# A change to a kernel

A Trainium2 kernel in raw Bass. Each change is traced through the code before it is run; then its result is given, and at the end why.

## The inputs

From the reference program:

~~~python
D_MODEL = 1024
BATCH = 1
SEQ = 512
DEPTH = 2
CHUNK = 64
QBLOCK = 128
EPS = 1e-6
ADA_STD = 0.2
D_FF = 4 * D_MODEL
MIX_A = D_MODEL // 2
POOL_WINDOWS = (2, 4, 8, 16)
POOL_GROUPS = len(POOL_WINDOWS)
POOL_CH = MIX_A // POOL_GROUPS
MIX_B = D_MODEL - MIX_A
SSM_GROUP = 16
SSM_GROUPS = MIX_B // SSM_GROUP
SSM_STATE = 64
DT_MIN = 1e-3
DT_MAX = 1e-1
HEAD_DIM = 64
C_HEADS = (D_MODEL // 2) // HEAD_DIM
D_HEADS = (D_MODEL // 2) // HEAD_DIM
C_W = C_HEADS * HEAD_DIM
D_W = D_HEADS * HEAD_DIM
IDX_HEADS = 8
IDX_DIM = 64
IDX_SCALE = (IDX_HEADS ** -0.5) * (IDX_DIM ** -0.5)
TOPK_MAX = 256
IN_CD_WIDTHS = (C_W, C_W, C_W, IDX_HEADS * IDX_DIM, IDX_DIM, IDX_HEADS, D_W, D_W, D_W)
IN_CD = sum(IN_CD_WIDTHS)
N_EVEN = (DEPTH + 1) // 2
N_ODD = DEPTH // 2
kernel_name = "hybrid_pool_s5_dsa_stickbreak_trunk"
_drawn_inputs = setup_inputs
def setup_inputs(seed: int = 0) -> dict:
    key = jax.random.key(seed)
    ks = jax.random.split(key, 26)
    f32 = jnp.float32
    nrm = lambda k, shape, s: jax.random.normal(k, shape, f32) * s
    D = D_MODEL
    G, P, C = SSM_GROUPS, SSM_STATE, SSM_GROUP
    return {
        "x": nrm(ks[0], (BATCH, SEQ, D), 1.0),
        "c": nrm(ks[1], (BATCH, D), 1.0),
        "norm_g": 1.0 + nrm(ks[2], (DEPTH, 2, D), 0.1),
        "ada_w": nrm(ks[3], (DEPTH, 2, D, 3 * D), ADA_STD * D ** -0.5),
        "ada_b": nrm(ks[4], (DEPTH, 2, 3 * D), 0.01),
        "mlp_w1": nrm(ks[5], (DEPTH, D, D_FF), D ** -0.5),
        "mlp_w2": nrm(ks[6], (DEPTH, D_FF, D), D_FF ** -0.5),
        "ab_w_in": nrm(ks[7], (N_EVEN, D, MIX_A + MIX_B), D ** -0.5),
        "ab_w_out": nrm(ks[8], (N_EVEN, MIX_A + MIX_B, D), (MIX_A + MIX_B) ** -0.5),
        "pool_w": nrm(ks[9], (N_EVEN, POOL_GROUPS, POOL_CH, POOL_CH), POOL_CH ** -0.5),
        "pool_scale": 1.0 + nrm(ks[10], (N_EVEN, MIX_A), 0.1),
        "ssm_lam_re": -0.5 + nrm(ks[11], (N_EVEN, G, P), 0.01),
        "ssm_lam_im": jnp.pi * jnp.arange(P, dtype=f32) + nrm(ks[12], (N_EVEN, G, P), 0.01),
        "ssm_log_dt": jax.random.uniform(ks[13], (N_EVEN, G), f32, math.log(DT_MIN), math.log(DT_MAX)),
        "ssm_b_re": nrm(ks[14], (N_EVEN, G, P, C), (2 * C) ** -0.5),
        "ssm_b_im": nrm(ks[15], (N_EVEN, G, P, C), (2 * C) ** -0.5),
        "ssm_c_re": nrm(ks[16], (N_EVEN, G, C, P), (2 * P) ** -0.5),
        "ssm_c_im": nrm(ks[17], (N_EVEN, G, C, P), (2 * P) ** -0.5),
        "ssm_d": nrm(ks[18], (N_EVEN, MIX_B), 1.0),
        "glu_w": nrm(ks[19], (N_EVEN, MIX_B, MIX_B), MIX_B ** -0.5),
        "glu_b": nrm(ks[20], (N_EVEN, MIX_B), 0.01),
        "cd_w_in": nrm(ks[21], (N_ODD, D, IN_CD), D ** -0.5),
        "cd_w_out": nrm(ks[22], (N_ODD, C_W + D_W, D), (C_W + D_W) ** -0.5),
        "final_g": 1.0 + nrm(ks[23], (D,), 0.1),
    }
def setup_inputs(seed=0):
    import zlib
    import numpy as np
    out = dict(_drawn_inputs(seed))
    spreads = {}
    factors = {'ssm_lam_re': 64.0,
     'ssm_b_re': 3.076,
     'ssm_b_im': 3.373,
     'ssm_c_re': 3.248,
     'ssm_c_im': 3.056,
     'glu_b': 25.979}
    for name, (base, spread) in spreads.items():
        noise = np.random.default_rng([zlib.crc32(name.encode()), seed]).standard_normal(out[name].shape)
        drawn = base * np.exp(spread * noise) if base else spread * noise
        out[name] = __import__('jax').numpy.asarray(drawn.astype(out[name].dtype))
    for name, factor in factors.items():
        out[name] = (out[name] * factor).astype(out[name].dtype)
    return out
~~~

## The kernel

This version passes the check below. Parts that the changes do not touch are left out, as marked.

~~~python
import math
import concourse.bass as bass
from concourse import mybir
ALU = mybir.AluOpType
ACT = mybir.ActivationFunctionType
F32 = mybir.dt.float32
F32R = mybir.dt.float32r
I32 = mybir.dt.int32
AX_X = mybir.AxisListType.X
P = 128
D = 1024
L = 512
KC = D // P
NB = L // P
FF = 4 * D
SLOT = 256
QUARTERS = 4
QT = FF // QUARTERS // P
EPS = 1e-6
CHUNK = 64
HALF = D // 2
G, S, C = 32, 64, 16
RUN = P // C
NRUN = L // RUN
GT = G // 2
WINDOWS = (2, 4, 8, 16)
PAD = 16
H, HD = 8, 64
TOPK = 128
IDX_SCALE = (8 ** -0.5) * (64 ** -0.5)
SLOPES = [2.0 ** (-8.0 * (h + 1) / H) for h in range(H)]
UNSEEN = -1.0e30
TAKEN = -3.0e38
FAR = 1.0e30
ADA_Q = 3 * D // 4
ADA_RING = 3
ADA_FIRST = 10
def trunk(nc, x, c, norm_g, ada_w, ada_b, mlp_w1, mlp_w2, ab_w_in, ab_w_out, pool_w, pool_scale,
          ssm_lam_re, ssm_lam_im, ssm_log_dt, ssm_b_re, ssm_b_im, ssm_c_re, ssm_c_im, ssm_d,
          glu_w, glu_b, cd_w_in, cd_w_out, final_g, out):
    cursor = [(nc.sbuf_base + 63) // 64 * 64]
    def place(name, shape, dt=F32, offset=None):
        size = 4 * math.prod(shape[1:])
        if offset is None:
            offset = cursor[0]
            cursor[0] += (size + 31) // 32 * 32
        return nc.alloc_sbuf_tensor_at(name, shape, dt, offset=offset)
    xT = place("xT", [P, KC, L])
    h_at = cursor[0]
# ... lines 50 to 57 left out
    ada_acc = place("ada_acc", [P, ADA_Q])
# ... lines 59 to 62 left out
    mods = place("mods", [P, 4, 24])
# ... lines 64 to 70 left out
    ada_acc_b = place("ada_acc_b", [P, ADA_Q], F32, offset=work_b_at)
# ... lines 72 to 75 left out
    def lay(at, name, shape, dt=F32):
        t = place(name, shape, dt, offset=at[0])
        at[0] += (4 * math.prod(shape[1:]) + 31) // 32 * 32
        return t
    ada_first = place("ada_first", [P, ADA_FIRST, ADA_Q], F32, offset=w_at)
    at = [h_at]
# ... lines 82 to 90 left out
    at = [arena]
# ... lines 92 to 96 left out
    g_ni = lay(at, "g_ni", [P, GT, RUN + 1, C])
    toep = lay(at, "toep", [P, G, P])
# ... lines 99 to 102 left out
    u_run = lay(at, "u_run", [P, G, NRUN])
    rot_c = lay(at, "rot_c", [P, GT, NRUN])
    rot_s = lay(at, "rot_s", [P, GT, NRUN])
    assert at[0] <= nc.sbuf_usable_end, (at[0], nc.sbuf_usable_end)
    at = [f_at]
    ub = lay(at, "ub", [P, 4, RUN, NRUN])
    kr = place("kr", [2 * C, GT, P], F32, offset=at[0])
    ua = lay(at, "ua", [P, 4, L + PAD])
    at = [f_at]
    b_re = lay(at, "b_re", [P, GT, NRUN])
    b_im = lay(at, "b_im", [P, GT, NRUN])
    y_act = place("y_act", [P, 4, L], F32, offset=f_at)
    at = [e_at]
    s_re = lay(at, "s_re", [P, GT, NRUN])
    s_im = lay(at, "s_im", [P, GT, NRUN])
    s_t1 = lay(at, "s_t1", [P, GT, NRUN])
    s_t2 = lay(at, "s_t2", [P, GT, NRUN])
    sq_x = place("sq_x", [P, 4, L], F32, offset=e_at + 8192)
    f_tmp = place("f_tmp", [P, GT, RUN, C], F32, offset=e_at)
    y_run = place("y_run", [P, G, NRUN], F32, offset=e_at)
    at = [e_at]
# ... lines 124 to 128 left out
    at = [u_at]
# ... lines 130 to 136 left out
    at = [u_at + 8192]
# ... lines 138 to 143 left out
    at = [arena]
# ... lines 145 to 148 left out
    at = [arena]
# ... lines 150 to 161 left out
    at = [idx_at]
# ... lines 163 to 170 left out
    def probs(step, i):
        if step % 2:
            return probs_b[:, p_at[i]:p_at[i] + (i + 1) * P]
        return work[i][:, 0:(i + 1) * P]
    y_out = place("y_out", [P, NB, D], F32, offset=arena)
    psum = nc.alloc_psum_tensor("psum", [P, 8 * L], F32)
    bank = [psum[:, i * L:(i + 1) * L] for i in range(8)]
    u_dram = nc.dram_tensor("u_scratch", (HALF, L), F32, kind="Internal").ap()
    y_dram = nc.dram_tensor("y_scratch", (HALF, L), F32, kind="Internal").ap()
    def sem(name):
        return nc.alloc_semaphore(name)
    def cols(w, c0, n=SLOT):
        return w.rearrange("(k p) n -> p k n", p=P)[:, :, c0:c0 + n]
    slots = []
    AB_IN = len(slots)
    slots += [cols(ab_w_in[0], c0) for c0 in (HALF, HALF + SLOT, 0, SLOT)]
    GLU = len(slots)
    slots += [glu_w[0].rearrange("(k p) n -> p k n", p=P)]
    AB_OUT = len(slots)
    slots += [cols(ab_w_out[0], c0) for c0 in range(0, D, SLOT)]
    MLP = [len(slots)]
    slots += [None] * (8 * QUARTERS)
    CD_IN = len(slots)
    CD = dict(qc=0, kc=512, vc=1024, qi=1536, ki=2048, wi=2112, qd=2120, kd=2632, vd=3144)
# ... lines 195 to 197 left out
        for half in range(1 if name == "ki" else 2):
            cd_slots.append((name, half))
            slots.append(None if name == "ki" else cols(cd_w_in[0], CD[name] + half * SLOT))
    KI = CD_IN + cd_slots.index(("ki", 0))
    CD_OUT = len(slots)
# ... lines 203 to 205 left out
    NSLOT = len(slots)
# ... lines 207 to 216 left out
    first_tile, drains = [], []
# ... lines 218 to 228 left out
    tile_done = sem("tile_done")
# ... lines 230 to 242 left out
    ada_used = sem("ada_used")
    ada_used_pe = sem("ada_used_pe")
    ada_sum = sem("ada_sum")
    mods_part = sem("mods_part")
# ... lines 247 to 278 left out
    u_out = sem("u_out")
# ... lines 280 to 283 left out
    x_squared = sem("x_squared")
    sq_ready = sem("sq_ready")
    u_in = sem("u_in")
    ua_pad = sem("ua_pad")
    ua_ready = sem("ua_ready")
    pooled = sem("pooled")
    pool_ps = sem("pool_ps")
    pool_free = sem("pool_free")
    inj_ps = sem("inj_ps")
    states = sem("states")
    y_ps = sem("y_ps")
    y_copied = sem("y_copied")
    y_out_s = sem("y_out_s")
    y_in = sem("y_in")
    gelu_hi = sem("gelu_hi")
    gelu_lo = sem("gelu_lo")
    gate_act = sem("gate_act")
    cat_mid = sem("cat_mid")
    cat_hi = sem("cat_hi")
    cat_ready = sem("cat_ready")
# ... lines 304 to 334 left out
    def w1_src(layer, q, i):
        return mlp_w1[layer].rearrange("(k p) n -> p k n", p=P)[
            :, :, bass.ds(q * (FF // QUARTERS) + i * SLOT, SLOT)]
    def w2_src(layer, q, i):
        v = mlp_w2[layer].rearrange("(k p) n -> p k n", p=P)
        return v[:, bass.ds(q * QT, QT), i * SLOT:(i + 1) * SLOT]
    ADA_STEPS = 8 * 4
    ADA_EARLY = 8 * 3
    ADA_PE = 8
    def ada_src(a, qt, k):
        return ada_w[a // 2, a % 2, k * P:(k + 1) * P, bass.ds(qt * ADA_Q, ADA_Q)]
    block = nc.Block()
    block.__enter__()
    @block.sync
    def _(sp):
        def rows(v):
            return v.rearrange("(r c) -> r c", c=P)
# ... lines 352 to 356 left out
        def load(n, src, q=None):
            if n >= 2:
                sp.wait_ge(lo_ready, n - 1 + (0 if q is None else 8 * q))
            dst = raw[n % 2][:, :, :]
            if n == GLU:
                dst = dst.rearrange("p a b -> p (a b)").rearrange("p (k n) -> p k n", k=4)
            sp.dma_start(dst, src).then_inc(raw_in[n % 2], 16)
        def load_ada(e):
            u = e // 8
# ... lines 366 to 377 left out
        def more_ada(count):
            for _ in range(count):
                load_ada(ada_next[0])
                ada_next[0] += 1
# ... lines 382 to 411 left out
        def quarter(layer, q):
            n0 = MLP[layer]
            for i in range(8):
                load(n0 + i, w1_src(layer, q, i) if i < 4 else w2_src(layer, q, i - 4), q)
                if layer == 0:
                    for e in (2 * i, 2 * i + 1):
                        sp.wait_ge(ada_used, 2 * ADA_STEPS - ADA_PE - 16 + e + 1 + 16 * q)
                        sp.dma_start(ada_l1_ring[:, e, :], ada_src(2 + e // 8, q, e % 8))\
                          .then_inc(ada_l1[i], 16)
# ... lines 421 to 439 left out
        def own(ins):
            pool_n[0] += 1
            ins.then_inc(pool_own, 1)
        def settle():
            pool.wait_ge(pool_own, pool_n[0])
# ... lines 445 to 454 left out
        def square_tile(k, wait):
            wait()
            if squares[0]:
                pool.wait_ge(sumsq_ready, squares[0])
            if k == 0:
                ins = pool.tensor_tensor(sumsq[:, :], xT[:, k, :], xT[:, k, :], ALU.mult)
            else:
                own(pool.tensor_tensor(work[3][:, 0:L], xT[:, k, :], xT[:, k, :], ALU.mult))
                settle()
                ins = pool.tensor_tensor(sumsq[:, :], sumsq[:, :], work[3][:, 0:L], ALU.add)
            ins.then_inc(sumsq_ready, 1)
            squares[0] += 1
        pool.wait_ge(powers, 1)
        pool.wait_ge(c_ready, 1)
        def bc(c_t):
            return c_t[:, :, :].unsqueeze(2).to_broadcast([P, GT, RUN + 1, C])
        def bp(p_t):
            return p_t[:, :, :].unsqueeze(3).to_broadcast([P, GT, RUN + 1, C])
        def tt(o, a, b, op):
            own(pool.tensor_tensor(o, a, b, op))
            settle()
# ... lines 476 to 483 left out
        def normalise():
            norms[0] += 1
            pool.wait_ge(rstd_ready, norms[0])
            for k in range(KC):
                if k >= 2:
                    pool.wait_ge(h_ready, 8 * (norms[0] - 1) + k - 1)
                pool.tensor_tensor(work[k % 2][:, 0:L], xT[:, k, :], rstd[:, :], ALU.mult)\
                    .then_inc(xn_ready, 1)
# ... lines 492 to 536 left out
        def mlp(layer):
            with pool.Fori(0, QUARTERS) as q:
                quarter(layer, q)
            squares[0] += 8 * QUARTERS
            pool_n[0] += 7 * QUARTERS
# ... lines 542 to 546 left out
        own(pool.affine_select(out=tri[:, :], in_=tri[:, :], compare_op=ALU.is_ge, fill=0.0,
                               base=0, pattern=[[-1, P]], channel_multiplier=1))
# ... lines 549 to 551 left out
        def keep_causal(buf, j, signal):
            v = buf[:, z_at[j]:z_at[j] + P]
            ins = pool.affine_select(out=v, in_=v, compare_op=ALU.is_gt, fill=0.0, base=0,
                                     pattern=[[1, P]], channel_multiplier=-1)
            ins.then_inc(signal, 1)
# ... lines 557 to 571 left out
    def _(act):
        def own(ins):
            act_n[0] += 1
            ins.then_inc(act_own, 1)
        def settle():
            act.wait_ge(act_own, act_n[0])
        def rows(v):
            return v.rearrange("(r c) -> r c", c=P)
# ... lines 580 to 592 left out
        def prep(n, q=None):
            m, over = n, 0
            if q is not None:
                over = q
            act.wait_ge(raw_in[n % 2], landed[n] + 64 * over)
            if n >= 2:
                act.wait_ge(tile_done, first_tile[n - 1] + 16 * over)
            w = 2 * HD + 8 if n == KI else SLOT
            act.activation(w_hi[n % 2][:, :, 0:w], raw[n % 2][:, :, 0:w], ACT.Copy).then_inc(hi_ready, 1)
        act.wait_ge(params, 1)
        act.activation(sm[:, 0, :], pb[:, 56:72], ACT.Exp).then_inc(setup_act, 1)
# ... lines 604 to 615 left out
        def norm_rstd():
            norms[0] += 1
            act.wait_ge(norm_sum, norms[0])
            own(act.activation(rstd[:, :], bank[6], ACT.Ln, scale=1.0 / D, bias=eps_t[:, 0:1]))
            settle()
            act.activation(rstd[:, :], rstd[:, :], ACT.Exp, scale=-0.5).then_inc(rstd_ready, 1)
        def modulate(a):
            act.wait_ge(mods_ready, a + 1)
            for k in range(KC):
                act.wait_ge(xn_ready, 8 * a + k + 1)
                act.activation(h_hi[:, k, :], work[k % 2][:, 0:L], ACT.Identity,
                               scale=mods[:, a, 8 + k:9 + k], bias=mods[:, a, k:k + 1]).then_inc(hh_ready, 1)
        norm_rstd()
        for i in range(8):
            act.wait_ge(mats_ps, i + 1)
            dst = (e_re, e_im)[i // 4][:, (i % 4) * 4:(i % 4) * 4 + 4, :]
            act.activation(dst.rearrange("p t n -> p (t n)"), bank[4 + i % 2], ACT.Copy).then_inc(mats_out, 1)
        for i in range(8, 12):
            act.wait_ge(mats_ps, i + 1)
            t = (i - 8) * 4
            act.activation(kr[:, t:t + 4, :].rearrange("p t n -> p (t n)"), bank[4 + i % 2][0:2 * C, :],
                           ACT.Copy).then_inc(mats_out, 1)
        act.wait_ge(ada_used_pe, ADA_PE)
        act.wait_ge(ada_used, ADA_EARLY - ADA_PE)
        prep(0)
        modulate(0)
        def copy_tile(t, dst, src=None, **kw):
            act.wait_ge(tile_done, t + 1)
            act.activation(dst, bank[t % 4] if src is None else src, ACT.Copy, **kw).then_inc(act_drain, 1)
        def u_by_runs():
            act.wait_ge(u_out, 16 * 4)
            act.wait_ge(rot_ready, 1)
            for m in range(RUN):
                j = RUN - 1 - m
                act.dma_start(u_run[m * C:(m + 1) * C, :, :],
                              u_dram.rearrange("(g c) t -> c g t", c=C)[:, :, j * NRUN:(j + 1) * NRUN])\
                   .then_inc(u_in, 16)
        for n in range(AB_IN, GLU):
# ... lines 654 to 656 left out
            for r in range(2):
                t = first_tile[n] + r
                if n < AB_IN + 2:
                    ct = 2 * (n - AB_IN) + r
                    copy_tile(t, ub[:, ct, :, :], bank[t % 4].rearrange("p (k j) -> p j k", j=RUN))
                    act.wait_ge(act_drain, drains[t][1])
                    act.dma_start(u_dram[ct * P:(ct + 1) * P, :],
                                  ub[:, ct, :, :].rearrange("p j k -> p (j k)")).then_inc(u_out, 16)
                else:
                    act.wait_ge(toep_in, 16 * 2 * RUN)
                    copy_tile(t, ua[:, 2 * (n - AB_IN - 2) + r, PAD:])
        for half in range(2):
            for b in (2 * half, 2 * half + 1):
                act.wait_ge(y_ps, b + 1)
                dst = y_run[:, :, :].rearrange("p (t g) k -> p g t k", g=2)[:, b % 2, half * 8:half * 8 + 8, :]
                act.activation(dst, bank[b].rearrange("p (t k) -> p t k", k=NRUN), ACT.Copy)\
                   .then_inc(y_copied, 1)
            act.wait_ge(y_copied, 2 * half + 2)
            g0 = half * G // 2
            for i in range(RUN):
                act.dma_start(
                    y_dram.rearrange("(g c) t -> c g t", c=C)[:, g0:g0 + G // 2, i * NRUN:(i + 1) * NRUN],
                    y_run[i * C:(i + 1) * C, g0:g0 + G // 2, :]).then_inc(y_out_s, 16)
        act.wait_ge(y_out_s, 16 * 2 * RUN)
        for ct in range(4):
            act.dma_start(y_t[:, ct, :], y_dram[ct * P:(ct + 1) * P, :]).then_inc(y_in, 16)
        prep(AB_OUT)
        for g in range(4):
            act.wait_ge(pool_ps, g + 1)
            act.activation(h_hi[:, g, :], bank[4 + g], ACT.Identity, scale=pb[:, 16 + g:17 + g])\
               .then_inc(cat_hi, 1)
        act.wait_ge(y_in, 16 * 4)
        for ct in range(4):
            own(act.activation(y_act[:, ct, :], y_t[:, ct, :], ACT.Gelu_apprx_tanh))
            settle()
            act.activation(yg_hi[:, ct, :], y_act[:, ct, :], ACT.Copy).then_inc(gelu_hi, 1)
        for m in range(4):
            t = first_tile[GLU] + m
            act.wait_ge(tile_done, t + 1)
            act.activation(gate_t[:, m, :], bank[t % 4], ACT.Sigmoid, bias=pb[:, 20 + m:21 + m])\
               .then_inc(act_drain, 1)
        for m in range(4):
            act.wait_ge(cat_mid, m + 1)
            act.activation(h_hi[:, 4 + m, :], cat_f[:, m, :], ACT.Copy).then_inc(cat_hi, 1)
        for n in range(AB_OUT, MLP[0]):
            prep(n + 1)
        norm_rstd()
        modulate(1)
        def quarter(layer, q, last=False):
            n0, t0 = MLP[layer], first_tile[MLP[layer]]
            a0 = 32 * layer
            for i in range(8):
                if not (last and i == 7):
                    prep(n0 + i + 1, q)
                if i < 4:
                    for r in range(2):
                        t = 2 * i + r
                        act.wait_ge(tile_done, t0 + t + 1 + 16 * q)
                        if t >= 2:
                            act.wait_ge(a_ready, a0 + t - 1 + 8 * q)
# ... lines 717 to 725 left out
        def index_relu():
            cnt = 0
            for i in range(1, NB):
                for h in range(8):
                    act.wait_ge(idx_ps, cnt + 1)
                    if cnt >= 2:
                        act.wait_ge(idx_acc, cnt - 1)
                    act.activation(work[cnt % 2][:, 0:(i + 1) * P], bank[4 + cnt % 4][:, 0:(i + 1) * P],
                                   ACT.Relu).then_inc(idx_rel, 1)
                    cnt += 1
        for j, (name, half) in enumerate(cd_slots):
# ... lines 737 to 753 left out
        def out_hi(pair):
            for tile, b, signal in ((pair, 7, oc_ps), (4 + pair, 6, o_ps)):
                act.wait_ge(signal, 2 * pair + 2)
                act.activation(h_hi[:, tile, :], bank[b], ACT.Copy).then_inc(cat_hi, 1)
        act.wait_ge(tile_done, first_tile[CD_OUT])
        for step in range(H + 1):
            if step < H:
# ... lines 761 to 765 left out
                for j in range(NB):
                    act.wait_ge(z_ps, NB * step + j + 1)
                    act.activation(z[:, z_at[j]:z_at[j] + (NB - j) * P], bank[j % 2][:, 0:(NB - j) * P],
                                   ACT.Copy).then_inc(z_copied, 1)
            if step >= 1:
                for i in range(NB):
# ... lines 772 to 774 left out
                    act.activation(pT[:, 0:i + 1, i * P:(i + 1) * P],
                                   bank[4 + i % 2][:, 0:(i + 1) * P].rearrange("p (j q) -> p j q", q=P),
                                   ACT.Copy).then_inc(t_copied, 1)
            if step >= 3 and step % 2 == 1:
                out_hi((step - 3) // 2)
# ... lines 780 to 804 left out
        for k in range(KC):
            act.wait_ge(fin_ps, k + 1)
            act.activation(y_out[:, :, k * P:(k + 1) * P], bank[k % 4].rearrange("p (t n) -> p t n", n=P),
                           ACT.Copy).then_inc(fin_copied, 1)
    @block.vector
    def _(dve):
        def own(ins):
            dve_n[0] += 1
            ins.then_inc(dve_own, 1)
        def settle():
            dve.wait_ge(dve_own, dve_n[0])
        def tt(o, a, b, op):
            own(dve.tensor_tensor(o, a, b, op))
            settle()
        def ts(o, a, s1, s2, op0, op1=ALU.bypass):
            own(dve.tensor_scalar(o, a, s1, s2, op0, op1))
            settle()
        def stt(o, a, s1, b, op0, op1):
            own(dve.scalar_tensor_tensor(out=o, in0=a, scalar=s1, in1=b, op0=op0, op1=op1))
            settle()
        ada_e = [ADA_PE]
        def ada_step():
            e = ada_e[0]
            ada_e[0] += 1
            k = e % 8
            if e < ADA_EARLY:
                buf, at_, signal = ada_first, e % ADA_FIRST, ada_in0
                dve.wait_ge(signal[at_], 16 * (e // ADA_FIRST + 1))
            else:
                buf, at_, signal = ada_ring, (e - ADA_EARLY) % ADA_RING, ada_in
                dve.wait_ge(signal[at_], 16 * ((e - ADA_EARLY) // ADA_RING + 1))
            acc = ada_acc_b if e // 8 == 2 else ada_acc
            if k == 0:
                ins = dve.tensor_scalar(acc[:, :], buf[:, at_, :], pb[:, 0:1], None, ALU.mult)
            else:
                dve.wait_ge(ada_used, e - ADA_PE)
                ins = dve.scalar_tensor_tensor(out=acc[:, :], in0=buf[:, at_, :], scalar=pb[:, k:k + 1],
                                               in1=acc[:, :], op0=ALU.mult, op1=ALU.add)
            ins.then_inc(ada_used, 1)
        def ada_steps(count):
            for _ in range(count):
                ada_step()
# ... lines 847 to 864 left out
        DT, LRDT, TH, RED, MAG, MAG8, SIN, SINH, COS, AR, AI, DEN, RD, X1, X2, ZR, ZI, K_, CU, SU, \
            RC, RS = (0, 1, 2, 3, 4, 5, 6, 7, 8, 9, 10, 11, 12, 13, 14, 15, 16, 17, 18, 19, 20, 21)
        def v(i):
            return sm[:, i, :]
        lr, li = pb[:, 24:40], pb[:, 40:56]
        M, A, SB = ALU.mult, ALU.add, ALU.subtract
# ... lines 871 to 928 left out
        settle()
        dve.sem_inc(c_ready, 1)
        def ada_collect_early():
            n = 6 * ADA_EARLY // 8
            dve.wait_ge(ada_sum, ADA_EARLY // 8)
            dve.tensor_tensor(mods[:, 0, 0:n], bank[7][:, 0:n], pa[:, 32:32 + n], A)\
               .then_inc(mods_part, ADA_EARLY // 8)
        def ada_collect(u):
            a, qt = u // 4, u % 4
            dve.wait_ge(ada_sum, u + 1)
            dve.tensor_tensor(mods[:, a, qt * 6:qt * 6 + 6], bank[7][:, 0:6],
                              pa[:, 32 + a * 24 + qt * 6:32 + a * 24 + qt * 6 + 6], A)\
               .then_inc(mods_part, 1)
        def ada_scale(a, parts):
            dve.wait_ge(mods_part, parts)
            dve.scalar_tensor_tensor(out=mods[:, a, 8:16], in0=mods[:, a, 8:16], scalar=1.0,
                                     in1=pa[:, a * 8:a * 8 + 8], op0=A, op1=M).then_inc(mods_ready, 1)
            dve.wait_ge(mods_ready, a + 1)
        def ada_gate(a, parts):
            dve.wait_ge(mods_part, parts)
            own(dve.tensor_scalar(mods[:, a, 16:24], mods[:, a, 16:24], 1.0, None, A))
            settle()
# ... lines 951 to 966 left out
        def fb(b):
            return b[:, :, :].unsqueeze(2).to_broadcast([P, GT, RUN, C])
        def fp(p):
            return p[:, :, 0:RUN].unsqueeze(3).to_broadcast([P, GT, RUN, C])
# ... lines 971 to 981 left out
        ada_scale(0, 3)
        def prep(n, q=None):
            dve.wait_ge(hi_ready, n + 1 + (0 if q is None else 8 * q))
            w = 2 * HD + 8 if n == KI else SLOT
            dve.tensor_tensor(w_lo[n % 2][:, :, 0:w], raw[n % 2][:, :, 0:w],
                              w_hi[n % 2][:, :, 0:w].bitcast(F32), SB).then_inc(lo_ready, 1)
        prep(0)
        def modulate(a):
            for k in range(KC):
                dve.wait_ge(xn_ready, 8 * a + k + 1)
                own(dve.tensor_scalar(work[2 + k % 2][:, 0:L], work[k % 2][:, 0:L],
                                      mods[:, a, 8 + k:9 + k], mods[:, a, k:k + 1], M, A))
                settle()
                dve.wait_ge(hh_ready, 8 * a + k + 1)
                dve.tensor_tensor(h_lo[:, k, :], work[2 + k % 2][:, 0:L], h_hi[:, k, :].bitcast(F32), SB)\
                   .then_inc(h_ready, 1)
# ... lines 998 to 1009 left out
        def double():
            tt(v(X1), v(CU), v(CU), M)
            tt(v(X2), v(SU), v(SU), M)
            tt(v(SU), v(CU), v(SU), M)
            ts(v(SU), v(SU), 2.0, None, M)
            tt(v(CU), v(X1), v(X2), SB)
# ... lines 1016 to 1042 left out
        prep(3)
        dve.wait_ge(toep_in, 16 * 2 * RUN)
        own(dve.memset(ua[:, :, 0:PAD], 0.0))
        settle()
        dve.sem_inc(ua_pad, 1)
        ada_steps(8)
        def flat(t):
            return t[:, :, :].rearrange("p t k -> p (t k)")
        xr, xi = psum[:, 4 * L:6 * L], psum[:, 6 * L:8 * L]
        dve.wait_ge(inj_ps, 1)
        tt(flat(s_re), xr, flat(rot_c), M)
        tt(flat(s_t1), xi, flat(rot_s), M)
        tt(flat(s_im), xi, flat(rot_c), M)
        tt(flat(s_t2), xr, flat(rot_s), M)
        tt(flat(s_re), flat(s_re), flat(s_t1), A)
        tt(flat(s_im), flat(s_im), flat(s_t2), SB)
        for s_ in (s_re, s_im):
            for t in range(GT):
                own(dve.tensor_tensor_scan(s_[:, t, :], keep[:, 16 + t:17 + t].to_broadcast([P, NRUN]),
                                           s_[:, t, :], 0.0, M, A))
        settle()
        dve.wait_ge(u_out, 64)
        own(dve.memset(b_re[:, :, 0:1], 0.0))
        own(dve.memset(b_im[:, :, 0:1], 0.0))
        tt(flat(s_t1), flat(s_re), flat(rot_c), M)
        tt(flat(s_t2), flat(s_im), flat(rot_s), M)
        tt(b_re[:, :, 1:], s_t1[:, :, 0:NRUN - 1], s_t2[:, :, 0:NRUN - 1], SB)
        tt(flat(s_t1), flat(s_re), flat(rot_s), M)
        tt(flat(s_t2), flat(s_im), flat(rot_c), M)
        dve.tensor_tensor(b_im[:, :, 1:], s_t1[:, :, 0:NRUN - 1], s_t2[:, :, 0:NRUN - 1], A)\
           .then_inc(states, 1)
        ada_collect(3)
        ada_gate(0, 4)
        ada_steps(8)
        prep(GLU)
        for g in range(4):
            dve.wait_ge(cat_hi, g + 1)
            dve.scalar_tensor_tensor(out=h_lo[:, g, :], in0=bank[4 + g], scalar=pb[:, 16 + g:17 + g],
                                     in1=h_hi[:, g, :].bitcast(F32), op0=M, op1=SB).then_inc(cat_ready, 1)
        ada_collect(4)
        ada_steps(8)
        prep(AB_OUT)
        ada_collect(5)
        ada_steps(8)
        for ct in range(4):
            dve.wait_ge(gelu_hi, ct + 1)
            dve.tensor_tensor(yg_lo[:, ct, :], y_act[:, ct, :], yg_hi[:, ct, :].bitcast(F32), SB)\
               .then_inc(gelu_lo, 1)
        for m in range(4):
            dve.wait_ge(act_drain, drains[first_tile[GLU] + m][1])
            dve.tensor_tensor(cat_f[:, m, :].rearrange("p (k j) -> p j k", j=RUN),
                              gate_t[:, m, :].rearrange("p (j k) -> p j k", j=RUN),
                              y_act[:, m, :].rearrange("p (j k) -> p j k", j=RUN), M).then_inc(cat_mid, 1)
        for m in range(4):
            dve.wait_ge(cat_hi, 4 + m + 1)
            dve.tensor_tensor(h_lo[:, 4 + m, :], cat_f[:, m, :], h_hi[:, 4 + m, :].bitcast(F32), SB)\
               .then_inc(cat_ready, 1)
        def residual(t, k, a, q=None):
            over = 0 if q is None else q
            dve.wait_ge(tile_done, t + 1 + 16 * over)
            dve.scalar_tensor_tensor(out=xT[:, k, :], in0=bank[t % 4], scalar=mods[:, a, 16 + k:17 + k],
                                     in1=xT[:, k, :], op0=M, op1=A).then_inc(dve_drain, 1)
# ... lines 1105 to 1117 left out
        modulate(1)
        def quarter(layer, q, last=False):
            n0, t0 = MLP[layer], first_tile[MLP[layer]]
            a0 = 32 * layer
            for i in range(8):
                if not (last and i == 7):
                    prep(n0 + i + 1, q)
                if layer == 0:
                    for r in range(2):
# ... lines 1127 to 1132 left out
                        else:
                            dve.wait_ge(ada_used, 2 * ADA_STEPS - ADA_PE + e + 16 * q)
                            ins = dve.scalar_tensor_tensor(out=ada_acc[:, :], in0=src,
                                                           scalar=pb[:, k:k + 1], in1=ada_acc[:, :],
                                                           op0=M, op1=A)
                        ins.then_inc(ada_used, 1)
                for r in range(2):
                    t = 2 * i + r
# ... lines 1141 to 1150 left out
                    else:
                        if t == 8:
                            dve.wait_ge(sumsq_ready, (KC if layer == 0 else 2 * KC + 8 * QUARTERS) + 8 * q)
                        residual(t0 + t, t - 8, 2 * layer + 1, q)
                if layer == 0 and i % 4 == 3:
                    s = i // 4
                    dve.wait_ge(ada_sum, 8 + s + 1 + 2 * q)
                    dve.tensor_tensor(mods[:, 2 + s, bass.ds(q * 6, 6)], bank[7][:, 0:6],
                                      pa[:, bass.ds(q * 6 + 32 + (2 + s) * 24, 6)], A).then_inc(mods_part, 1)
        with dve.Fori(0, QUARTERS) as q:
            quarter(0, q)
# ... lines 1162 to 1166 left out
        def block_score(i):
            return score[:, sc_at[i]:sc_at[i] + (i + 1) * P]
# ... lines 1169 to 1186 left out
        def take_round(i):
            own(dve.max(out=top8, in_=block_score(i)))
            settle()
            own(dve.match_replace(out=block_score(i), in_to_replace=top8, in_values=block_score(i),
                                  imm_value=TAKEN))
            settle()
# ... lines 1193 to 1206 left out
        for j, (name, half) in enumerate(cd_slots):
# ... lines 1208 to 1217 left out
        def out_lo(pair):
            for r, (tile, b) in enumerate(((pair, 7), (4 + pair, 6))):
                dve.wait_ge(cat_hi, 8 + 2 * pair + r + 1)
                dve.tensor_tensor(h_lo[:, tile, :], bank[b], h_hi[:, tile, :].bitcast(F32), SB)\
                   .then_inc(cat_ready, 1)
        def softplus_sum(head):
            dve.wait_ge(z_soft, head + 1)
            dve.scalar_tensor_tensor(out=sp_sb[head % 2][:, :], in0=z_sb[head % 2][:, :], scalar=0.0,
                                     in1=sp_sb[head % 2][:, :], op0=ALU.max, op1=A).then_inc(sp_diag, 1)
# ... lines 1227 to 1279 left out
    def _(pe):
        def mm(o, lhsT, rhs, start, stop, **kw):
            return nc.tensor.matmul(o, lhsT, rhs, start=start, stop=stop, **kw)
        def transpose(o, in_):
            n = in_.shape[0]
            return nc.tensor.transpose(o, in_, ident[0:n, 0:n])
        def product(o, w, x_, first, last):
            (w_h, w_l), (x_h, x_l) = w, x_
            mm(o, w_h, x_h, first, False)
            mm(o, w_h, x_l, False, False)
            return mm(o, w_l, x_h, False, last)
        pe.wait_ge(consts, 2)
        pe.wait_ge(c_in, 16)
        transpose(bank[7][:, 0:KC], raw_c[:, :]).then_inc(c_ps, 1)
        pe.wait_ge(small_in, 16 * 7)
        transpose(bank[4][:, 0:P], raw_a[:, :])
# ... lines 1296 to 1304 left out
        def x_squares(k):
            if k == 0:
                pe.wait_ge(c_ready, 1)
            pe.wait_ge(x_squared, k + 1)
            mm(bank[6], ones[:, :], sq_x[:, k % 4, :], k == 0, k == KC - 1)\
                .then_inc(norm_sum if k == KC - 1 else norm_part, 1)
        def ada_early(e):
            pe.wait_ge(ada_in0[e % ADA_FIRST], 16 * (e // ADA_FIRST + 1))
            for j in range(6):
                o = bank[7][:, e // 8 * 6 + j:e // 8 * 6 + j + 1]
                last = mm(o, ada_first[:, e % ADA_FIRST, j * P:(j + 1) * P], pb[:, e % 8:e % 8 + 1],
                          e == 0 and j == 0, e == ADA_PE - 1 and j == 5, skip_group_check=True)
            last.then_inc(ada_used_pe, 1)
            if e == ADA_PE - 1:
                pe.wait_ge(ada_used_pe, ADA_PE)
                pe.sem_inc(ada_sum, 1)
# ... lines 1321 to 1325 left out
                pe.wait_ge(x_squared, k - 3)
                x_squares(k - 4)
            for b in range(NB):
                last = transpose(bank[k % 4][:, b * P:(b + 1) * P], x_nat[:, b, k * P:(k + 1) * P])
            last.then_inc(xT_ps, 1)
        for k in range(KC - 4, KC):
            x_squares(k)
        def ada_sums(value, unit, q=None):
            early = unit < ADA_EARLY // 8
            if not early:
                pe.wait_ge(mods_part, unit)
            pe.wait_ge(ada_used, value - ADA_PE)
            acc, c0 = (ada_acc_b if early and unit == 2 else ada_acc), (6 * unit if early else 0)
            for j in range(6):
                last = mm(bank[7][:, c0 + j:c0 + j + 1], acc[:, j * P:(j + 1) * P], ones[:, 0:1], True, True)
            last.then_inc(ada_sum, 1)
        norms = [1]
        def norm(value):
            pe.wait_ge(sumsq_ready, value)
            pe.wait_ge(rstd_ready, norms[0])
            mm(bank[6], ones[:, :], sumsq[:, :], True, True).then_inc(norm_sum, 1)
            norms[0] += 1
        for e in range(4, ADA_PE):
# ... lines 1349 to 1372 left out
        def slot_ready(n, q=None):
            pe.wait_ge(lo_ready, n + 1 + (0 if q is None else 8 * q))
        def tile_free(t, q=None):
            if t >= 4:
                by_dve, count = drains[t - 4]
                pe.wait_ge(dve_drain if by_dve else act_drain, count + (0 if q is None else 8 * q))
        def weight(n, k, c0, w=P):
            return w_hi[n % 2][:, k, c0:c0 + w], w_lo[n % 2][:, k, c0:c0 + w]
        def h(k, c0=0, w=L):
            return h_hi[:, k, c0:c0 + w], h_lo[:, k, c0:c0 + w]
        def tile(n, t, r, q=None, moving=h):
            tile_free(t, q)
            for k in range(8):
                last = product(bank[t % 4], weight(n, k, r * P), moving(k), k == 0, k == 7)
            last.then_inc(tile_done, 1)
        def first_tiles(n, t, ready, value, q=None, moving=h):
            for r in range(2):
                tile_free(t + r, q)
            for k in range(8):
                pe.wait_ge(ready, value(k))
                for r in range(2):
                    last = product(bank[(t + r) % 4], weight(n, k, r * P), moving(k), k == 0, k == 7)
                    if k == 7:
                        last.then_inc(tile_done, 1)
        def plain_slots(n0, count, ready, base):
            for n in range(n0, n0 + count):
                slot_ready(n)
                if n == n0:
                    first_tiles(n, first_tile[n], ready, lambda k: base + k + 1)
                else:
                    for r in range(2):
                        tile(n, first_tile[n] + r, r)
        def injections():
            pe.wait_ge(u_in, 16 * RUN)
            pe.wait_ge(mods_part, 3)
            for g in range(G):
                t, p0 = g // 2, S * (g % 2)
                for e_, b0 in ((e_re, 4), (e_im, 6)):
                    o = bank[b0 + t // 8][p0:p0 + S, (t % 8) * NRUN:(t % 8 + 1) * NRUN]
                    last = mm(o, e_[:, t, p0:p0 + S], u_run[:, g, :], True, True)
            last.then_inc(inj_ps, 1)
        plain_slots(AB_IN, 3, h_ready, 0)
        injections()
        plain_slots(AB_IN + 3, 1, h_ready, 0)
        pe.wait_ge(toep_in, 16 * 2 * RUN)
        pe.wait_ge(act_drain, drains[first_tile[GLU] - 1][1])
        def y_at(g):
            t = g // 2
            return bank[g % 2 + t // 8 * 2][:, (t % 8) * NRUN:(t % 8 + 1) * NRUN]
        for g in range(G):
            mm(y_at(g), toep[:, g, :], u_run[:, g, :], g % 16 < 2, False, skip_group_check=True)
        pe.wait_ge(states, 1)
        for g in range(G):
            t, p0 = g // 2, S * (g % 2)
            for g_, b_ in ((g_re, b_re), (g_ni, b_im)):
                last = mm(y_at(g), g_[p0:p0 + S, t, 1:, :].rearrange("p m c -> p (m c)"),
                          b_[p0:p0 + S, t, :], False, g_ is g_ni and g % 16 >= 14, skip_group_check=True)
            if g % 16 >= 14:
                last.then_inc(y_ps, 1)
        ada_sums(8 * 4, 3)
        pe.wait_ge(poolw_in, 16)
        for g in range(4):
            pe.wait_ge(pooled, g + 1)
            if g == 3:
                pe.wait_ge(mods_part, 4)
            mm(bank[4 + g], pool_w_t[:, g, :], ua[:, g, PAD:], True, True).then_inc(pool_ps, 1)
        pe.wait_ge(cat_ready, 4)
        ada_sums(8 * 5, 4)
        ada_sums(8 * 6, 5)
        slot_ready(GLU)
        pe.wait_ge(y_copied, 4)
        glu_h = w_hi[GLU % 2][:, :, :].rearrange("p a b -> p (a b)").rearrange("p (k n) -> p k n", k=4)
        glu_l = w_lo[GLU % 2][:, :, :].rearrange("p a b -> p (a b)").rearrange("p (k n) -> p k n", k=4)
        t = first_tile[GLU]
        for m in range(4):
            tile_free(t + m)
        for k in range(4):
            pe.wait_ge(gelu_lo, k + 1)
            for m in range(4):
# ... lines 1452 to 1454 left out
                if k == 3:
                    last.then_inc(tile_done, 1)
        for i in range(4):
            n = AB_OUT + i
# ... lines 1459 to 1467 left out
        def a(k):
            return a_hi[:, k, :], a_lo[:, k, :]
# ... lines 1470 to 1487 left out
        def index_products():
            pe.wait_ge(act_drain, drains[first_tile[KI] + 1][1])
            cnt = 0
            for i in range(1, NB):
                for hh in range(8):
                    if cnt >= 4:
                        pe.wait_ge(idx_rel, cnt - 3)
                    p0 = HD * (hh % 2)
                    mm(bank[4 + cnt % 4][:, 0:(i + 1) * P], qi_t[p0:p0 + HD, hh // 2, i * P:(i + 1) * P],
                       ki_t[p0:p0 + HD, 0:(i + 1) * P], True, True).then_inc(idx_ps, 1)
                    cnt += 1
            pe.wait_ge(idx_rel, cnt)
        for j, (name, half) in enumerate(cd_slots):
# ... lines 1501 to 1526 left out
        def dsa_cat(pair):
            return 8 + 2 * pair + 1
        def stick_cat(pair):
            return 8 + 2 * pair + 2
# ... lines 1531 to 1600 left out
INPUTS = ["x", "c", "norm_g", "ada_w", "ada_b", "mlp_w1", "mlp_w2", "ab_w_in", "ab_w_out", "pool_w",
          "pool_scale", "ssm_lam_re", "ssm_lam_im", "ssm_log_dt", "ssm_b_re", "ssm_b_im", "ssm_c_re",
          "ssm_c_im", "ssm_d", "glu_w", "glu_b", "cd_w_in", "cd_w_out", "final_g"]
def kernel(**inputs):
# ... lines 1605 to 1609 left out
    for name in INPUTS:
        a = np.ascontiguousarray(inputs[name])
        arrays[f"in_{name}"] = a
        args.append(nc.dram_tensor(f"in_{name}", a.shape, mybir.dt.from_np(a.dtype),
                                   kind="ExternalInput").ap())
    out = nc.dram_tensor("out", (1, L, D), F32, kind="ExternalOutput")
# ... lines 1616 to 1619 left out
~~~

## The check

Each version is built for the chip and then run in the instruction-level simulator with its race detector on. The run must end, and the outputs must be finite and agree with the reference within bounds. A version can fail by a data race, a semaphore race, a deadlock, NaN or inf, wrong values, a read of memory that it has not written, or a refusal by the build. The simulator fills memory that was never written with NaN and refuses most reads of bytes that still belong to an earlier tile.

## Change 1, to the kernel above

~~~diff
--- before.py
+++ after.py
@@ -109,8 +109,8 @@
     kr = place("kr", [2 * C, GT, P], F32, offset=at[0])
     ua = lay(at, "ua", [P, 4, L + PAD])
     at = [f_at]
-    b_re = lay(at, "b_re", [P, GT, NRUN])
-    b_im = lay(at, "b_im", [P, GT, NRUN])
+    b_re = lay(at, "b_re", [P, GT, 2, NRUN])
+    b_im = place("b_im", [P, GT, 2, NRUN], F32, offset=h_at + 4 * KC * L + 2 * KC * L)
     y_act = place("y_act", [P, 4, L], F32, offset=f_at)
     at = [e_at]
     s_re = lay(at, "s_re", [P, GT, NRUN])
@@ -290,6 +290,7 @@
     pool_ps = sem("pool_ps")
     pool_free = sem("pool_free")
     inj_ps = sem("inj_ps")
+    inj_read = sem("inj_read")
     states = sem("states")
     y_ps = sem("y_ps")
     y_copied = sem("y_copied")
@@ -665,12 +666,12 @@
                 else:
                     act.wait_ge(toep_in, 16 * 2 * RUN)
                     copy_tile(t, ua[:, 2 * (n - AB_IN - 2) + r, PAD:])
+        prep(AB_OUT)
         for half in range(2):
             for b in (2 * half, 2 * half + 1):
                 act.wait_ge(y_ps, b + 1)
-                dst = y_run[:, :, :].rearrange("p (t g) k -> p g t k", g=2)[:, b % 2, half * 8:half * 8 + 8, :]
-                act.activation(dst, bank[b].rearrange("p (t k) -> p t k", k=NRUN), ACT.Copy)\
-                   .then_inc(y_copied, 1)
+                act.activation(y_run[:, b * 8:b * 8 + 8, :].rearrange("p g k -> p (g k)"), bank[b],
+                               ACT.Copy).then_inc(y_copied, 1)
             act.wait_ge(y_copied, 2 * half + 2)
             g0 = half * G // 2
             for i in range(RUN):
@@ -680,7 +681,6 @@
         act.wait_ge(y_out_s, 16 * 2 * RUN)
         for ct in range(4):
             act.dma_start(y_t[:, ct, :], y_dram[ct * P:(ct + 1) * P, :]).then_inc(y_in, 16)
-        prep(AB_OUT)
         for g in range(4):
             act.wait_ge(pool_ps, g + 1)
             act.activation(h_hi[:, g, :], bank[4 + g], ACT.Identity, scale=pb[:, 16 + g:17 + g])\
@@ -833,7 +833,7 @@
             else:
                 buf, at_, signal = ada_ring, (e - ADA_EARLY) % ADA_RING, ada_in
                 dve.wait_ge(signal[at_], 16 * ((e - ADA_EARLY) // ADA_RING + 1))
-            acc = ada_acc_b if e // 8 == 2 else ada_acc
+            acc = ada_acc_b if e // 8 in (2, 5) else ada_acc
             if k == 0:
                 ins = dve.tensor_scalar(acc[:, :], buf[:, at_, :], pb[:, 0:1], None, ALU.mult)
             else:
@@ -935,8 +935,9 @@
                .then_inc(mods_part, ADA_EARLY // 8)
         def ada_collect(u):
             a, qt = u // 4, u % 4
+            c0 = 6 * (u % 2)
             dve.wait_ge(ada_sum, u + 1)
-            dve.tensor_tensor(mods[:, a, qt * 6:qt * 6 + 6], bank[7][:, 0:6],
+            dve.tensor_tensor(mods[:, a, qt * 6:qt * 6 + 6], bank[7][:, c0:c0 + 6],
                               pa[:, 32 + a * 24 + qt * 6:32 + a * 24 + qt * 6 + 6], A)\
                .then_inc(mods_part, 1)
         def ada_scale(a, parts):
@@ -1049,11 +1050,14 @@
         def flat(t):
             return t[:, :, :].rearrange("p t k -> p (t k)")
         xr, xi = psum[:, 4 * L:6 * L], psum[:, 6 * L:8 * L]
+        dve.wait_ge(u_out, 64)
+        own(dve.memset(b_re[:, :, :, :], 0.0))
         dve.wait_ge(inj_ps, 1)
         tt(flat(s_re), xr, flat(rot_c), M)
         tt(flat(s_t1), xi, flat(rot_s), M)
         tt(flat(s_im), xi, flat(rot_c), M)
         tt(flat(s_t2), xr, flat(rot_s), M)
+        dve.sem_inc(inj_read, 1)
         tt(flat(s_re), flat(s_re), flat(s_t1), A)
         tt(flat(s_im), flat(s_im), flat(s_t2), SB)
         for s_ in (s_re, s_im):
@@ -1061,33 +1065,44 @@
                 own(dve.tensor_tensor_scan(s_[:, t, :], keep[:, 16 + t:17 + t].to_broadcast([P, NRUN]),
                                            s_[:, t, :], 0.0, M, A))
         settle()
-        dve.wait_ge(u_out, 64)
-        own(dve.memset(b_re[:, :, 0:1], 0.0))
-        own(dve.memset(b_im[:, :, 0:1], 0.0))
+        dve.wait_ge(tile_done, first_tile[GLU])
+        own(dve.memset(b_im[:, :, :, :], 0.0))
+        def to_blocks(b, op, last=False):
+            for g2 in range(2):
+                part = slice(S * g2, S * g2 + S)
+                ins = dve.tensor_tensor(b[part, :, g2, 1:], s_t1[part, :, 0:NRUN - 1],
+                                        s_t2[part, :, 0:NRUN - 1], op)
+                if last and g2 == 1:
+                    settle()
+                    ins.then_inc(states, 1)
+                else:
+                    own(ins)
+            if not last:
+                settle()
         tt(flat(s_t1), flat(s_re), flat(rot_c), M)
         tt(flat(s_t2), flat(s_im), flat(rot_s), M)
-        tt(b_re[:, :, 1:], s_t1[:, :, 0:NRUN - 1], s_t2[:, :, 0:NRUN - 1], SB)
+        to_blocks(b_re, SB)
         tt(flat(s_t1), flat(s_re), flat(rot_s), M)
         tt(flat(s_t2), flat(s_im), flat(rot_c), M)
-        dve.tensor_tensor(b_im[:, :, 1:], s_t1[:, :, 0:NRUN - 1], s_t2[:, :, 0:NRUN - 1], A)\
-           .then_inc(states, 1)
+        to_blocks(b_im, A, last=True)
         ada_collect(3)
         ada_gate(0, 4)
         ada_steps(8)
         prep(GLU)
+        ada_steps(8)
+        ada_collect(4)
+        ada_collect(5)
         for g in range(4):
             dve.wait_ge(cat_hi, g + 1)
             dve.scalar_tensor_tensor(out=h_lo[:, g, :], in0=bank[4 + g], scalar=pb[:, 16 + g:17 + g],
                                      in1=h_hi[:, g, :].bitcast(F32), op0=M, op1=SB).then_inc(cat_ready, 1)
-        ada_collect(4)
-        ada_steps(8)
         prep(AB_OUT)
-        ada_collect(5)
-        ada_steps(8)
+        ada_steps(4)
         for ct in range(4):
             dve.wait_ge(gelu_hi, ct + 1)
             dve.tensor_tensor(yg_lo[:, ct, :], y_act[:, ct, :], yg_hi[:, ct, :].bitcast(F32), SB)\
                .then_inc(gelu_lo, 1)
+        ada_steps(4)
         for m in range(4):
             dve.wait_ge(act_drain, drains[first_tile[GLU] + m][1])
             dve.tensor_tensor(cat_f[:, m, :].rearrange("p (k j) -> p j k", j=RUN),
@@ -1332,10 +1347,13 @@
             x_squares(k)
         def ada_sums(value, unit, q=None):
             early = unit < ADA_EARLY // 8
-            if not early:
+            if q is not None:
                 pe.wait_ge(mods_part, unit)
+            elif not early:
+                pe.wait_ge(mods_part, unit - 1)
             pe.wait_ge(ada_used, value - ADA_PE)
-            acc, c0 = (ada_acc_b if early and unit == 2 else ada_acc), (6 * unit if early else 0)
+            acc = ada_acc_b if q is None and unit in (2, 5) else ada_acc
+            c0 = 6 * unit if early else 0 if q is not None else 6 * (unit % 2)
             for j in range(6):
                 last = mm(bank[7][:, c0 + j:c0 + j + 1], acc[:, j * P:(j + 1) * P], ones[:, 0:1], True, True)
             last.then_inc(ada_sum, 1)
@@ -1416,29 +1434,28 @@
         plain_slots(AB_IN + 3, 1, h_ready, 0)
         pe.wait_ge(toep_in, 16 * 2 * RUN)
         pe.wait_ge(act_drain, drains[first_tile[GLU] - 1][1])
-        def y_at(g):
-            t = g // 2
-            return bank[g % 2 + t // 8 * 2][:, (t % 8) * NRUN:(t % 8 + 1) * NRUN]
+        def y_at(g, count=1):
+            return bank[g // 8][:, (g % 8) * NRUN:(g % 8 + count) * NRUN]
         for g in range(G):
-            mm(y_at(g), toep[:, g, :], u_run[:, g, :], g % 16 < 2, False, skip_group_check=True)
+            mm(y_at(g), toep[:, g, :], u_run[:, g, :], g % 8 == 0, False, skip_group_check=True)
+        pe.wait_ge(inj_read, 1)
+        ada_sums(8 * 4, 3)
         pe.wait_ge(states, 1)
-        for g in range(G):
-            t, p0 = g // 2, S * (g % 2)
+        for t in range(GT):
             for g_, b_ in ((g_re, b_re), (g_ni, b_im)):
-                last = mm(y_at(g), g_[p0:p0 + S, t, 1:, :].rearrange("p m c -> p (m c)"),
-                          b_[p0:p0 + S, t, :], False, g_ is g_ni and g % 16 >= 14, skip_group_check=True)
-            if g % 16 >= 14:
+                last = mm(y_at(2 * t, 2), g_[:, t, 1:, :].rearrange("p m c -> p (m c)"),
+                          b_[:, t, :, :].rearrange("p g k -> p (g k)"),
+                          False, g_ is g_ni and t % 4 == 3, skip_group_check=True)
+            if t % 4 == 3:
                 last.then_inc(y_ps, 1)
-        ada_sums(8 * 4, 3)
+        ada_sums(8 * 5, 4)
         pe.wait_ge(poolw_in, 16)
         for g in range(4):
             pe.wait_ge(pooled, g + 1)
             if g == 3:
-                pe.wait_ge(mods_part, 4)
+                ada_sums(8 * 6, 5)
+                pe.wait_ge(mods_part, 6)
             mm(bank[4 + g], pool_w_t[:, g, :], ua[:, g, PAD:], True, True).then_inc(pool_ps, 1)
-        pe.wait_ge(cat_ready, 4)
-        ada_sums(8 * 5, 4)
-        ada_sums(8 * 6, 5)
         slot_ready(GLU)
         pe.wait_ge(y_copied, 4)
         glu_h = w_hi[GLU % 2][:, :, :].rearrange("p a b -> p (a b)").rearrange("p (k n) -> p k n", k=4)
~~~

### Trace

1. Hunks in order.
 - `b_re` becomes [P,16,2,64] at `f_at`; `b_im` has the same shape at `h_at + 4*KC*L + 2*KC*L`.
 - New semaphore `inj_read`.
 - ACT: `prep(AB_OUT)` moves ahead of the y copies. `y_run` is filled linearly by bank.
 - DVE `ada_step`: unit 5 uses `ada_acc_b`. `ada_collect` reads bank 7 at `c0 = 6 * (u % 2)`.
 - DVE: early `b_re` memset, `inj_read`, `tile_done` wait, `to_blocks`. Unit 5 steps move before `ada_collect(4)`; unit 6 is split 4+4.
 - PE `ada_sums`: waits for `unit - 1` outside the loop, with alternating columns.
 - PE: y goes to bank g//8 with K=128 block products. `ada_sums` calls move and the `cat_ready` wait goes.

2. Do the new sizes fit? RUN=8, NRUN=64, GT=16. `b_re` takes 4*16*2*64 = 8192 bytes, the old total of `b_re` plus `b_im`. It covers exactly `ub` (4*8*64*4 = 8192), below `kr` and `ua`. The memset follows `dve.wait_ge(u_out, 64)`, so all four DMAs out of `ub` have landed. `b_im` begins at `h_at`+24576 and ends at +32768. With `h_hi` and `h_lo` 16384 bytes each in that order, this is `h_lo[:, 4:8]`; their placement lines are left out.

3. Who still reads `h_lo[:, 4:8]` when `b_im` is cleared? The AB_IN tiles do. `dve.wait_ge(tile_done, first_tile[GLU])` is a wait for 8 tiles, all of AB_IN. PE reaches the eighth after `injections()`, needing `prep(3)`, already passed by DVE, and ACT drains, which do not need `states`. No cycle. The next write of `h_lo[:, 4+m]` needs `cat_hi` 5 and up, which goes through gate, `y_copied` and `y_ps`, after the last `b_im` read. Closed.

4. Is the block product right? For t=0, `to_blocks` writes partitions 0..63 at g2=0 and 64..127 at g2=1; the rest is zero. `rhs` is [128,128], `lhsT` is `g_[:, 0, 1:, :]` at [128,128], output bank 0 columns 0..127, groups 0 and 1. For t=7, g=14: bank 1, columns 384..511. For t=15: bank 3, columns 384..511. Column 0 of each group's block stays zero from the memsets. Values match.

5. Are the accumulation flags sound? `g % 8 == 0` starts each bank once: g=0, 8, 16, 24. The start clears the bank's bits; groups 1..7 find clear bits and overwrite, then the state products add. The Trainium skill's PSUM page states this rule. `y_ps` rises at t=3, 7, 11, 15, four times. ACT copies bank b to groups 8b..8b+7, and half 0 sends groups 0..15 after `y_copied` 2. Good.

6. Is `states` sound? For the last call at g2=1, the instruction is emitted, then `settle()`, then `ins.then_inc(states, 1)`. The wait therefore sits behind the instruction and does not hold it back; `states` hangs on the g2=1 write only. Does that cover the g2=0 write? The outputs start in quadrants 0 and 2. The Trainium skill, on two Vector instructions with no wait between them, says an instruction whose output starts in another quadrant is held until earlier ones finish. On the chip this is ordered. A strict detector could still object, but no printed line decides it.

7. Does PE overwrite bank 7 while DVE reads injections? `inj_read` comes after four `tt` calls, each settled, and `ada_sums(8 * 4, 3)` follows `pe.wait_ge(inj_read, 1)`. Unit 3 uses columns 6..11, and `ada_collect(3)` waits for `ada_sum` 4. Ordered.

8. Unit 4: PE waits `mods_part` 3 and `ada_used` 32. The 32nd increment is e=39, issued after `ada_collect(3)` and `ada_gate(0, 4)`, which waited for `mods_part` 4. So the read of bank 7 ended before unit 4's writes.

9. Unit 5: is the same true? DVE now runs `ada_steps(8)` (e=40..47), then `ada_collect(4)`, which waits for `ada_sum` 5 and reads `bank[7][:, 0:6]`. PE at g==3 runs `ada_sums(8 * 6, 5)`: `pe.wait_ge(mods_part, unit - 1)` is a wait for 4, met by `ada_collect(3)`, and `ada_used` must reach 48-8=40, met by e=47. Then six matmuls write `bank[7][:, 6:12]`. The increment from e=47 precedes `ada_collect(4)` on DVE. That collect raises `mods_part` to 5, which PE does not wait for here. PE's other wait, `pooled` 4, comes from Pool and no printed line ties it to the collect.

10. Could order come in the other direction? `ada_collect(4)` needs only `ada_sum` 5, from unit 4. Unit 5's sums raise it to 6, which only `ada_collect(5)` asks for. So the VectorE read and TensorE writes have no order either way. The bytes differ, but bank and all four quadrants are shared. The Trainium skill's PSUM page says this raises `PSUM_COLLISION` even with disjoint columns. If `pooled` is already 4, both are released by e=47 and run together. The removed form waited for `mods_part` equal to `unit`, which excluded this.

11. Remaining accumulators: e=40 writes `ada_acc_b`, whose unit 2 reader finished before the early collect. e=48 writes `ada_acc` after `ada_collect(4)`. What else lives at `work_b_at` during pooling is left out. `mods_part` 6 protects the g=3 pool product in bank 7. The removed `cat_ready` wait is covered for bank 7, since unit 6 needs e=55, after DVE's four cat writes.

12. Deadlock? ACT `prep(AB_OUT)` waits for `raw_in[1]` and 8 tiles. Load 5 waits for `lo_ready` 4. DVE reaches e=39 and `prep(GLU)` without the y copies. Unit 5 preceded `prep(AB_OUT)` on DVE before as well. SP's full order is partly left out. PE reaches unit 4's and unit 5's sums without ACT's y copies. No cycle in the printed lines. In the layer-0 loop, `q is not None` keeps column 0 and the old wait, provided the unprinted call passes `q`.

13. Ranking: the unordered bank 7 access in steps 9 and 10 is the firm finding, timing-dependent if only real overlap counts. The `states` increment of step 6 is a weaker suspicion of the same class. Layout, values and progress appear sound. The forecast is a data race by PSUM bank conflict, with some chance that disjoint columns or timing let it through.

Verdict before the run: it fails with a data race (chance of passing: 38 in 100).

### Result

The version failed with a data race.

~~~text
PsumBankConflict: PSUM bank conflict (core 0): PE WRITE(psum) and the earlier DVE READ(psum) both use PSUM bank 7, partitions 0-31, and nothing orders them: the earlier instruction is DVE instruction #276 and engine PE is only synchronized with DVE instructions through #275.
Prior Instruction I-2863 : DVE TensorTensor wait:S[ada_sum]>=5 out=[dt.float32@mods_64_set+24:[[96, 128], [1, 6]]] in=[dt.float32@psum_set+3584:[[4096, 128], [1, 6]], dt.float32@pa_62_set+56:[[128, 128], [1, 6]]] op=AluOpType.add  update:S[mods_part]++1
Current Instruction I-4948 :  PE Matmult wait:S[ada_used]>=40 out=[dt.float32@psum_set+3590:[[4096, 128], [1, 1]]] in=[dt.float32@ones_61_set:[[128, 128], [1, 1]], dt.float32@ada_acc_b_73_set:[[768, 128], [1, 128]]] start_tensor_calc=True stop_tensor_calc=True tile_size=(128, 128) tile_position=(0, 0) 
~~~

## Trying a fix

Steps 9 and 10 found this fault: I-2863, `ada_collect(4)`, reads bank 7 columns 0..5 after `ada_sum` 5; I-4948, unit 5's first matmul, writes column 6 after `ada_used` 40. PE must wait for `mods_part` 5, so `unit - 1` becomes `unit` again.

~~~diff
--- before.py
+++ after.py
@@ -1351,5 +1351,5 @@
                 pe.wait_ge(mods_part, unit)
             elif not early:
-                pe.wait_ge(mods_part, unit - 1)
+                pe.wait_ge(mods_part, unit)
             pe.wait_ge(ada_used, value - ADA_PE)
             acc = ada_acc_b if q is None and unit in (2, 5) else ada_acc
~~~

Unit 5 now waits for `mods_part` 5, raised when the collect has read bank 7. No cycle forms: that collect needs only unit 4's sums, which PE issues earlier, and DVE reaches it before waiting for `cat_hi`. Units 3 and 4 get counts they can reach. The layout, the block products and the separate accumulator stay. Left-out uses of `work_b_at`, the pair of writes behind `states` and later unprinted calls remain the risk, and a small one. Chance of passing: 85 in 100.

The patched version passed the check.

The run confirms that the restored wait orders unit 5's sums behind `ada_collect(4)`, and that no deadlock or hidden fault follows in the simulator; the patched version was not run on a chip. It cures the fault. Given up is the overlap of those sums with unit 4's collect, so the alternating columns, though kept, now buy none there. Collecting unit 4 before e=47 would also order the pair, through `ada_used`.

## Why change 1 failed

By the Trainium skill's PSUM page, two engines must be kept apart by bank and quadrant, so alternating columns do not help. Before the change, `pe.wait_ge(mods_part, unit)` protected these lines, and unit 4 was collected before e=40 to 47. A chip would be harmed when the two accesses overlap: the run ends with status 1004, and the read can return wrong values. Whether they overlap depends on `pooled` 4 being met by then, and the Pool lines that raise it are left out; not run.

The trace in hindsight. Steps 9 and 10 decided it. Step 12 is partly false: "Unit 5 preceded `prep(AB_OUT)` on DVE before as well" holds for e=40 to 47 only; `ada_collect(5)` stood after `prep(AB_OUT)` and now stands ahead of it. Step 6's doubt over `ins.then_inc(states, 1)` is settled for the checker: the patched version keeps those lines and passes. For the chip, step 6 argued from the skill's model of held instructions; not run. Steps 2, 11 and 12 leaned on lines left out: the placement of `h_lo`, what shares `work_b_at`, the loads on SP, and the `q` argument in the loop.

To carry over. When a change gives two units separate columns of one PSUM bank and loosens the wait between them, check that each access is still ordered with every access by another engine to the same bank and 32-partition quadrant, and recount any semaphore whose increments were moved ahead of an access that they used to follow.
